# A change to a kernel

A Trainium2 kernel in raw Bass. Each change is traced through the code before it is run; then its result is given, and at the end why.

## The inputs

From the reference program:

~~~python
D_MODEL = 2048
BATCH = 1
SEQ = 256
DEPTH = 2
N_MIXERS = 2
N_S5 = (DEPTH + 1) // 2
N_DSA = DEPTH // 2
S5_GROUP = 16
S5_GROUPS = D_MODEL // S5_GROUP
S5_STATE = 64
DT_MIN = 0.001
DT_MAX = 0.1
N_HEADS = 16
HEAD_DIM = D_MODEL // N_HEADS
IDX_HEADS = 16
IDX_DIM = 64
TOPK_MAX = 256
Q_BLOCK = 128
ROPE_THETA = 10000.0
DSA_IN = 3 * D_MODEL + IDX_HEADS * IDX_DIM + IDX_HEADS + IDX_DIM
D_FF = ((8 * D_MODEL // 3 + 255) // 256) * 256
ALPHA = (2.0 * DEPTH) ** 0.25
BETA = (8.0 * DEPTH) ** -0.25
LN_EPS = 1e-5
kernel_name = "hybrid_s5_dsa_deepnorm_adaln"
_drawn_inputs = setup_inputs
def setup_inputs(seed: int = 0) -> dict:
    key = jax.random.key(seed)
    ks = jax.random.split(key, 24)
    f32 = jnp.float32
    D = D_MODEL
    def nrm(k, shape, scale):
        return jax.random.normal(k, shape, f32) * scale
    x = nrm(ks[0], (BATCH, SEQ, D), 1.0)
    c = nrm(ks[1], (BATCH, D), 1.0)
    positions = (jax.random.randint(ks[2], (BATCH, 1), 0, 4096) + jnp.arange(SEQ)[None, :]).astype(jnp.int32)
    ada_w = nrm(ks[3], (DEPTH, D, 6 * D), 0.1 * D ** -0.5)
    ada_b = nrm(ks[4], (DEPTH, 6 * D), 0.01)
    ln_g = 1.0 + nrm(ks[5], (DEPTH, 2, D), 0.02)
    ln_b = nrm(ks[6], (DEPTH, 2, D), 0.02)
    s5_in_w = nrm(ks[7], (N_S5, D, D), D ** -0.5)
    n_idx = jnp.arange(S5_STATE, dtype=f32)
    s5_a_re = -0.5 * jnp.exp(nrm(ks[8], (N_S5, S5_GROUPS, S5_STATE), 0.05))
    s5_a_im = math.pi * n_idx + nrm(ks[9], (N_S5, S5_GROUPS, S5_STATE), 0.05)
    s5_log_dt = jax.random.uniform(ks[10], (N_S5, S5_GROUPS), f32, math.log(DT_MIN), math.log(DT_MAX))
    s5_b_re = nrm(ks[11], (N_S5, S5_GROUPS, S5_STATE, S5_GROUP), (2 * S5_GROUP) ** -0.5)
    s5_b_im = nrm(ks[12], (N_S5, S5_GROUPS, S5_STATE, S5_GROUP), (2 * S5_GROUP) ** -0.5)
    s5_c_re = nrm(ks[13], (N_S5, S5_GROUPS, S5_GROUP, S5_STATE), S5_STATE ** -0.5)
    s5_c_im = nrm(ks[14], (N_S5, S5_GROUPS, S5_GROUP, S5_STATE), S5_STATE ** -0.5)
    s5_d = nrm(ks[15], (N_S5, D), 1.0)
    s5_glu_w = nrm(ks[16], (N_S5, D, 2 * D), D ** -0.5)
    s5_glu_w = s5_glu_w.at[:, :, :D].multiply(BETA)
    s5_glu_b = nrm(ks[17], (N_S5, 2 * D), 0.01)
    dsa_in_w = nrm(ks[18], (N_DSA, D, DSA_IN), D ** -0.5)
    dsa_out_w = nrm(ks[19], (N_DSA, D, D), BETA * D ** -0.5)
    ffn_w_in = nrm(ks[20], (DEPTH, D, 2 * D_FF), D ** -0.5)
    ffn_w_out = nrm(ks[21], (DEPTH, D_FF, D), BETA * D_FF ** -0.5)
    return {"x": x, "c": c, "positions": positions, "ada_w": ada_w, "ada_b": ada_b,
            "ln_g": ln_g, "ln_b": ln_b, "s5_in_w": s5_in_w, "s5_a_re": s5_a_re, "s5_a_im": s5_a_im,
            "s5_log_dt": s5_log_dt, "s5_b_re": s5_b_re, "s5_b_im": s5_b_im, "s5_c_re": s5_c_re,
            "s5_c_im": s5_c_im, "s5_d": s5_d, "s5_glu_w": s5_glu_w, "s5_glu_b": s5_glu_b,
            "dsa_in_w": dsa_in_w, "dsa_out_w": dsa_out_w, "ffn_w_in": ffn_w_in, "ffn_w_out": ffn_w_out}
def setup_inputs(seed=0):
    import zlib
    import numpy as np
    out = dict(_drawn_inputs(seed))
    spreads = {}
    factors = {'ada_b': 4.95,
     's5_a_re': 64.0,
     's5_a_im': 36.584,
     's5_log_dt': 37.856,
     's5_b_re': 48.496,
     's5_b_im': 51.208,
     's5_c_re': 49.584,
     's5_c_im': 49.576,
     's5_glu_b': 8.0}
    for name, (base, spread) in spreads.items():
        noise = np.random.default_rng([zlib.crc32(name.encode()), seed]).standard_normal(out[name].shape)
        drawn = base * np.exp(spread * noise) if base else spread * noise
        out[name] = __import__('jax').numpy.asarray(drawn.astype(out[name].dtype))
    for name, factor in factors.items():
        out[name] = (out[name] * factor).astype(out[name].dtype)
    return out
~~~

## The kernel

This version passes the check below. Parts that the changes do not touch are left out, as marked.

~~~python
from contextlib import ExitStack
import numpy as np
import concourse.bass as bass
from concourse import mybir
F32 = mybir.dt.float32
F32R = mybir.dt.float32r
I32 = mybir.dt.int32
ALU = mybir.AluOpType
ACT = mybir.ActivationFunctionType
AXX = mybir.AxisListType.X
ds = bass.ds
P = 128
SEQ = 256
TOK = SEQ // P
D = 2048
KT = D // P
DEPTH = 2
# ... lines 18 to 29 left out
NB = 512
UK = 2
RING = 4
CW = 1024
STAGE = 2 * D // CW
COLS = 2 * STAGE
AW = 512
AU = D // P
PE_AU = AU // RING
DVE_AU = AU - PE_AU
# ... lines 40 to 44 left out
TC = 64
# ... lines 46 to 56 left out
    for at, dim in ((0, HD), (HD // 2, IDX_DIM)):
# ... lines 58 to 63 left out
def build(nc, x, c, positions, ada_w, ada_b, ln_g, ln_b, s5_in_w, s5_a_re, s5_a_im, s5_log_dt, s5_b_re, s5_b_im,
          s5_c_re, s5_c_im, s5_d, s5_glu_w, s5_glu_b, dsa_in_w, dsa_out_w, ffn_w_in, ffn_w_out, consts, out):
    ctx = ExitStack()
    with ctx:
        K = 1024
# ... lines 69 to 73 left out
        for name, size in (("xz", 16 * K), ("hT_hi", 16 * K), ("hT_lo", 16 * K), ("aT_hi", 16 * K), ("aT_lo", 16 * K),
                           ("w_raw", 16 * K), ("w_hi", 16 * K), ("w_lo", 16 * K), ("growA", 8 * K), ("growB", 8 * K),
                           ("ada_raw", 16 * K), ("ada_acc", 4 * K), ("brow", 4 * K), ("lnrow", 8 * K), ("stgA", 4 * K),
                           ("stgB", 4 * K), ("uT", 16 * K), ("ident", 512), ("ones", 512), ("parT", 512),
                           ("sin", 768), ("cos", 768), ("modcol", 768), ("phase", 3 * K), ("small", 768)):
            region(name, size)
        base = (nc.sbuf_base + 31) // 32 * 32
        ctx.enter_context(nc.sbuf_tensor("slab", [P, top[0] // 4], F32))
        def at(name, where, shape, dtype=F32, plus=0):
            return nc.alloc_sbuf_tensor_at(name, shape, dtype, offset=base + MAP[where] + plus)
        xz = at("xz", "xz", [P, TOK, D])
        hT_hi = at("hT_hi", "hT_hi", [P, KT, SEQ], F32R)
        hT_lo = at("hT_lo", "hT_lo", [P, KT, SEQ], F32R)
        aT_hi = at("aT_hi", "aT_hi", [P, KT, SEQ], F32R)
        aT_lo = at("aT_lo", "aT_lo", [P, KT, SEQ], F32R)
        w_raw = at("w_raw", "w_raw", [P, RING, UK, NB])
        w_hi = at("w_hi", "w_hi", [P, RING, UK, NB], F32R)
        w_lo = at("w_lo", "w_lo", [P, RING, UK, NB], F32R)
        grow = at("grow", "growA", [P, 2 * D])
        ada_raw = at("ada_raw", "ada_raw", [P, ARING, AW])
# ... lines 94 to 99 stand in the diff
        stg = [at("stgA", "stgA", [P, TOK, NB]), at("stgB", "stgB", [P, TOK, NB])]
        ident = at("ident", "ident", [P, P])
        ones = at("ones", "ones", [P, P])
        parT = at("parT", "parT", [P, P])
        sin_t = at("sin_t", "sin", [P, 192])
        cos_t = at("cos_t", "cos", [P, 192])
        modcol = at("modcol", "modcol", [P, 4 * DEPTH * KT])
        csil = at("csil", "small", [P, KT])
        dcol = at("dcol", "small", [P, KT], plus=64)
        scol = at("scol", "small", [P, KT], plus=128)
        bcol = at("bcol", "small", [P, KT], plus=192)
        stats = at("stats", "small", [P, TOK, 4, 6], plus=256)
        mv = at("mv", "small", [P, TOK, 2], plus=448)
        rstd = at("rstd", "small", [P, TOK, 2], plus=480)
        wic = at("wic", "small", [P, TOK, IDX_HEADS], plus=512)
        soft = at("soft", "small", [P, 4, 4], plus=640)
        uT = at("uT", "uT", [P, KT, SEQ])
        st = [at("st0", "w_hi", [P, TC, 2, PAIRS]), at("st1", "growB", [P, TC, 2, PAIRS])]
        uc = at("uc", "lnrow", [P, 2, 4, 4, TC])
        y_in = at("y_in", "stgA", [P, KT, TC])
        y_act = at("y_act", "stgB", [P, KT, TC])
        Btab = [at("B_re_tab", "aT_hi", [P, KT, P]), at("B_im_tab", "aT_hi", [P, KT, P], plus=8 * K)]
        Ctab = [at("C_re_tab", "aT_lo", [P, KT, P]), at("C_im_tab", "aT_lo", [P, KT, P], plus=8 * K)]
        prod = at("prod", "phase", [P, 2, 2, PAIRS])
        tmp = at("tmp", "phase", [P, 2, PAIRS], plus=1024)
        carry = at("carry", "phase", [P, 2, PAIRS], plus=1536)
        lam4 = at("lam4", "phase", [P, 2, 2, PAIRS], plus=2048)
        Bnat = [at("Bnat_re", "w_hi", [P, STATE, GSIZE]), at("Bnat_im", "w_hi", [P, STATE, GSIZE], plus=4 * K)]
        Cnat = [at("Cnat_re", "w_hi", [P, KT, STATE], plus=8 * K), at("Cnat_im", "w_hi", [P, KT, STATE], plus=12 * K)]
        Bbar = [at("Bbar_re", "w_lo", [P, GSIZE, 2, STATE]), at("Bbar_im", "w_lo", [P, GSIZE, 2, STATE], plus=8 * K)]
        Btmp = [at("Btmp0", "aT_hi", [P, STATE, GSIZE]), at("Btmp1", "aT_hi", [P, STATE, GSIZE], plus=4 * K)]
        Bdiag = [at("Bdiag_re", "hT_hi", [P, PAIRS, 2, GSIZE]), at("Bdiag_im", "hT_hi", [P, PAIRS, 2, GSIZE], plus=8 * K)]
        Cmask = [at("Cmask_re", "hT_lo", [P, KT, 2, STATE]), at("Cmask_im", "hT_lo", [P, KT, 2, STATE], plus=8 * K)]
        scratch = [0]
        def pre(name, shape, dtype=F32):
            t = at(name, "uT", shape, dtype, plus=scratch[0])
# ... lines 136 to 164 left out
        assert scratch[0] <= 16 * K
        qkT = at("qkT", "aT_hi", [P, 2 * HEADS, SEQ])
        v = at("v", "uT", [P, TOK, D])
        qiT = at("qiT", "lnrow", [P, IDX_HEADS // 2, SEQ])
        kiT = at("kiT", "phase", [P, SEQ], plus=2048)
        selb = at("selb", "phase", [P, TOK, SEQ])
        rt = at("rt", "phase", [P, NB])
        causal = at("causal", "hT_hi", [P, TOK, SEQ])
        score = at("score", "hT_hi", [P, 2, SEQ], plus=2 * K)
        relu = at("relu", "hT_hi", [P, 2, SEQ], plus=4 * K)
        off = at("off", "hT_hi", [P, TOK, SEQ], plus=6 * K)
        best = at("best", "hT_hi", [P, 8], plus=8 * K)
        logit = at("logit", "stgA", [P, 2, SEQ])
        prob = at("prob", "stgA", [P, 2, SEQ], plus=2 * K)
        probT = at("probT", "stgB", [P, 2, SEQ])
        PS = [ctx.enter_context(nc.psum_tensor("psA", [P, TOK, NB], F32)),
              ctx.enter_context(nc.psum_tensor("psB", [P, TOK, NB], F32))]
        T = ctx.enter_context(nc.psum_tensor("psT", [P, 2, NB], F32))
        M = ctx.enter_context(nc.psum_tensor("psM", [P, 2, NB], F32))
        def sem(name):
            return ctx.enter_context(nc.semaphore(name))
        w_landed = [sem(f"w_landed{n}") for n in range(RING)]
        w_hi_ready, w_lo_ready, w_used = sem("w_hi_ready"), sem("w_lo_ready"), sem("w_used")
        ada_landed = [sem(f"ada_landed{n}") for n in range(ARING)]
        ada_used, brow_landed, chunk_summed, chunk_stored = (sem("ada_used"), sem("brow_landed"), sem("chunk_summed"),
# ... lines 190 to 195 stand in the diff
        rope_ready, rows_landed, row_used = sem("rope_ready"), [sem("rows_landed0"), sem("rows_landed1")], sem("row_used")
        glub_landed = sem("glub_landed")
        xn_ready, scale_ready, h_hi, h_ready = sem("xn_ready"), sem("scale_ready"), sem("h_hi"), sem("h_ready")
        var_ready, std_ready = sem("var_ready"), sem("std_ready")
        gained = sem("gained")
        dve = sem("dve")
        const_ready, constants = sem("const_ready"), sem("constants")
        x_landed, in_landed, b_landed, cm_landed = sem("x_landed"), sem("in_landed"), sem("b_landed"), sem("cm_landed")
        pe_prep, act_prep, dve_prep = sem("pe_prep"), sem("act_prep"), sem("dve_prep")
        uT_ready, uc_ready, bu_full, bu_read = sem("uT_ready"), sem("uc_ready"), sem("bu_full"), sem("bu_read")
        rec, states_ready, y_full, y_ready, g_ready, g_hi, s5_done = (
            sem("rec"), sem("states_ready"), sem("y_full"), sem("y_ready"), sem("g_ready"), sem("g_hi"), sem("s5_done"))
        idx_full, idx_relu, idx_read, sel_ready = sem("idx_full"), sem("idx_relu"), sem("idx_read"), sem("sel_ready")
        lg_full, lg_ready, exp_done, p_ready, pT_full, pT_ready, o_full, o_hi, o_ready = (
            sem("lg_full"), sem("lg_ready"), sem("exp_done"), sem("p_ready"), sem("pT_full"), sem("pT_ready"),
            sem("o_full"), sem("o_hi"), sem("o_ready"))
        out_ready, out_landed = sem("out_ready"), sem("out_landed")
        class Run:
            def __init__(self, kind, n, w, col, row=0, units=KT // UK, layer=0, part=0, ada=(), before=None):
                self.kind, self.n, self.w, self.row, self.units = kind, n, w, row, units
                self.col = col
                self.step = 2 * NB if col[1] - col[0] == NB else NB
                self.layer, self.part, self.before = layer, part, before
# ... lines 219 to 221 left out
                self.width = IDX_HEADS + IDX_DIM if kind == "ki" else NB
        s5_in = Run("u", 2, s5_in_w[0], (0, NB), ada=[(0, 2, 0)], before="x")
        glu = Run("glu", 4, s5_glu_w[0], (D, 0), ada=[(0, 2, 2), (2, 4, 4)], before="s5")
        runs = [s5_in, glu]
        parts = [4, 4, 3]
        for layer in range(DEPTH):
            if layer == 1:
                runs += [Run("rope", 4, dsa_in_w[0], (0, NB), layer=1, ada=[(0, 4, 21)], before="ln"),
                         Run("v", 2, dsa_in_w[0], (2 * D, 2 * D + NB), layer=1, ada=[(0, 2, 25)]),
# ... lines 231 to 233 left out
            done = 0
# ... lines 235 to 245 left out
        unit = turn = hs = aT_parts = norms = 0
        roped = 1
        use = [0, 0]
# ... lines 249 to 290 left out
        def product(r, i, s):
            return r.unit + i * r.per + (s + 1) * r.units
# ... lines 293 to 296 left out
        def _(sp):
# ... lines 298 to 310 left out
            def column(first, i, step):
                at_ = first + i * step
                return at_ if isinstance(at_, int) else sp.snap(at_)
            def ada_unit(first, k, layer, col):
                if not (isinstance(first, int) and first + k < ARING):
                    sp.wait_ge(ada_used, first + (k - ARING + 1))
                sp.dma_start(ada_raw[:, k % ARING], ada_w[layer, k * P:(k + 1) * P, ds(col, AW)]
                             ).then_inc(ada_landed[k % ARING], 16)
            def col_unit(ring, k, layer, col, used, summed):
                if ring == 1:
                    sp.wait_ge(col_used, used + (k - RING + 1))
                elif isinstance(used, int) and used == 0 and k < RING:
                    pass
                elif k % RING == RING - 1:
                    sp.wait_ge(col_used, used + k // RING)
                else:
                    sp.wait_ge(col_summed, summed + ((k // RING - 1) * (RING - 1) + k % RING + 1))
                sp.dma_start(col_raw[ring][:, k % RING], ada_w[layer, k * P:(k + 1) * P, ds(col, CW)]
                             ).then_inc(col_landed[k % RING], 16)
# ... lines 330 to 337 left out
            def w_unit(r, n, s, k, col):
                row = r.row + k * UK * P
                sp.dma_start(w_raw[:, n % RING, :, 0:r.width],
                             r.w[row:row + UK * P, ds(col, r.width)].rearrange("(k p) n -> p k n", p=P)
                             ).then_inc(w_landed[n % RING], 16)
# ... lines 343 to 355 left out
            for r in runs:
                if r is runs[0]:
                    sp.wait_ge(col_used, STAGE * PE_AU)
                    sp.wait_ge(col_summed, STAGE * DVE_AU)
                if r is glu:
                    sp.wait_ge(w_lo_ready, glu.unit)
                    col_chunks(1, STAGE, STAGE)
                for i, q, q_first in iterations(sp, r):
# ... lines 364 to 369 left out
                    for n in range(r.per):
                        s, k = divmod(n, r.units)
                        first = isinstance(i, int) and i == 0 and n < RING
                        early = r is glu and n == r.units - 1
                        if first and r is glu:
                            sp.wait_ge(col_used, STAGE * (PE_AU + AU) + (n - RING + 1))
                        elif not (first and r is runs[0]) and not (r is glu and n == r.units):
                            sp.wait_ge(w_lo_ready, u + (n - RING + 1 + early))
                        if not (first and r is runs[0]):
                            w_unit(r, n, s, k, col[s])
                        if q is not None:
                            if r is glu and n == 1:
                                sp.wait_ge(s5_done, SEQ // TC)
                            for k in ada_at(n, r.per):
                                ada_unit(ada_first, k, layer, ada_col)
            for chunk in range(4):
                sp.wait_ge(out_ready, chunk + 1)
                sp.dma_start(out.rearrange("b (a p) d -> p (b a) d", p=P)[:, :, chunk * NB:(chunk + 1) * NB],
                             xz[:, :, chunk * NB:(chunk + 1) * NB]).then_inc(out_landed, 16)
            sp.wait_ge(out_landed, 64)
        @block.gpsimd
        def _(pool):
            nc.gpsimd.memset(ident[:], 0.0).then_inc(const_ready, 1)
            nc.gpsimd.memset(ones[:], 1.0).then_inc(constants, 1)
# ... lines 394 to 400 left out
            def load_brow(q, q_first):
# ... lines 402 to 404 left out
                pool.dma_start(brow[:], ada_b[layer:layer + 1, ds(q * AW + (c0 - chunk0 * AW), AW)]).then_inc(brow_landed, 16)
# ... lines 406 to 414 left out
            for r in runs:
                if r.before == "ln":
                    if r.norm == 0:
                        pool.wait_ge(w_used, glu.unit + glu.n * glu.per)
# ... lines 419 to 422 left out
                if r is glu:
                    pool.wait_ge(s5_done, SEQ // TC)
                if r is attn_out:
                    pool.wait_ge(w_used, r.unit)
                    nc.gpsimd.memset(causal[:], 1.0).then_inc(const_ready, 1)
                    pool.wait_ge(const_ready, 2)
                    nc.gpsimd.affine_select(out=causal[:], in_=causal[:], compare_op=ALU.is_ge, fill=0.0, base=0,
                                            pattern=[[P, TOK], [-1, SEQ]], channel_multiplier=1).then_inc(constants, 1)
                if not r.ada and r.kind != "glu":
                    continue
                if r is s5_in:
                    pool.wait_ge(col_added, STAGE)
                for i, q, q_first in iterations(pool, r):
                    if r.kind == "glu":
                        pool.wait_ge(w_used, r.unit + i * r.per)
                        for which, c0 in ((0, D), (1, 0)):
                            pool.dma_start(glub[:, which], s5_glu_b[0:1, ds(i * NB + c0, NB)]).then_inc(glub_landed, 16)
# ... lines 440 to 444 left out
        def _(act):
            def hi_unit(u, n):
                act.wait_ge(w_landed[n % RING], u * (16 // RING) + (n // RING + 1) * 16)
                if not (isinstance(u, int) and u + n < RING):
                    act.wait_ge(w_used, u + (n - RING + 1))
                nc.scalar.activation(w_hi[:, n % RING], w_raw[:, n % RING], ACT.Copy).then_inc(w_hi_ready, 1)
# ... lines 451 to 455 left out
            nc.scalar.activation(csil[:], M[:, 0, 0:KT], ACT.Silu).then_inc(act_prep, 1)
            nc.scalar.activation(dcol[:], M[:, 0, KT:2 * KT], ACT.Copy)
            nc.scalar.activation(modcol[:], M[:, 0, 2 * P:3 * P], ACT.Copy).then_inc(bias_ready, 1)
            nc.scalar.activation(parT[:], M[:, 0, P:2 * P], ACT.Copy).then_inc(act_prep, 1)
# ... lines 460 to 462 left out
            for n in range(16):
# ... lines 464 to 466 left out
                nc.scalar.activation(tab[:, 4 * j:4 * j + 4, :], PS[n % 2][:, n // 2 % 2].rearrange("p (j m) -> p j m", m=P),
                                     ACT.Copy).then_inc(act_prep, 1)
            def make_h(r):
                act.wait_ge(scale_ready, r.h0 // 4 + 1)
                for g in range(4):
# ... lines 472 to 481 left out
                    nc.scalar.activation(hT_hi[:, 4 * g:4 * g + 4], h32, ACT.Copy).then_inc(h_hi, 1)
# ... lines 483 to 485 left out
            def read_T(r, i, k, dst, hi=False):
                act.wait_ge(T_full, r.turn + i * r.turns + (k + 1))
                n = dst.shape[1] if len(dst.shape) > 2 else 1
                src = T[:].rearrange("p a (b t) -> p (a b) t", t=SEQ)
                src = src[:, 0:n] if len(dst.shape) > 2 else src[:, 0]
                ins = nc.scalar.activation(dst, src, ACT.Copy)
                ins.then_inc(T_hi if hi else T_free, 1)
            def s5():
                quarters = 4 * (SEQ // TC)
                def fill(n):
# ... lines 496 to 498 left out
                    for g in range(4):
                        rows = slice(32 * g, 32 * g + 32)
                        ins = nc.scalar.activation(uc[rows, n % 2, :, g], uT[rows, 4 * j4:4 * j4 + 4, ch * TC:(ch + 1) * TC],
                                                   ACT.Copy)
# ... lines 503 to 507 left out
                for ch in range(SEQ // TC):
                    b = ch % 2
                    if ch == 0:
                        act.wait_ge(w_used, glu.unit)
                        act.wait_ge(chunk_stored, 2)
                    if ch >= 2:
                        act.wait_ge(y_full, ch - 1)
                    for f in range(KT):
                        act.wait_ge(bu_full, KT * ch + f + 1)
                        nc.scalar.activation(st[b][:, :, :, 4 * f:4 * f + 4].rearrange("p t r g -> p r g t"),
                                             PS[f % 4 // 2][:, f % 2].rearrange("p (r g t) -> p r g t", r=2, g=4),
                                             ACT.Copy).then_inc(bu_read, 1)
                        if f % 4 == 3 and 4 * ch + f // 4 + 2 < quarters:
# ... lines 521 to 526 stand in the diff
                if ch >= 1:
                    act.wait_ge(s5_done, ch)
                nc.scalar.activation(y_act[:], y_in[:], ACT.Gelu_apprx_tanh).then_inc(g_ready, 1)
                act.wait_ge(g_ready, ch + 1)
                nc.scalar.activation(hT_hi[:, :, ch * TC:(ch + 1) * TC], y_act[:], ACT.Copy).then_inc(g_hi, 1)
            def attention():
                n = 0
                for t in range(TOK):
                    for h in range(IDX_HEADS):
# ... lines 536 to 538 left out
                        else:
                            act.wait_ge(w_used, attn_out.unit)
                        nc.scalar.activation(relu[:, n % 2, 0:(t + 1) * P], PS[h % 2][:, h // 2 % 2, 0:(t + 1) * P],
                                             ACT.Relu, scale=IDX_DIM ** -0.5).then_inc(idx_relu, 1)
                        n += 1
                for a in range(TOK * HEADS + 2):
# ... lines 545 to 551 left out
                    if 1 <= a <= TOK * HEADS:
# ... lines 553 to 555 left out
                        nc.scalar.activation(probT[:, b % 2, 0:N], T[:, b % 2, 0:N], ACT.Copy).then_inc(pT_ready, 1)
                    if a >= 5 and a % 4 == 1:
# ... lines 558 to 560 left out
                        nc.scalar.activation(hT_hi[:, h:h + 4, t * P:(t + 1) * P],
                                             M[:, g % 2].rearrange("p (h t) -> p h t", t=P), ACT.Copy).then_inc(o_hi, 1)
            def finish(r, i, s):
                if r.kind in ("u", "v") or (r.kind in ("glu", "ff") and s == 0):
                    act.wait_ge(w_used, product(r, i, s))
                if r.kind == "u":
                    nc.scalar.activation(stg[s][:], PS[s][:], ACT.Copy).then_inc(ps_free[s], 1)
# ... lines 568 to 571 left out
                if r.kind == "v":
                    nc.scalar.activation(v[:, :, cols(i, s)], PS[s][:], ACT.Copy).then_inc(ps_free[s], 1)
# ... lines 574 to 586 left out
            for r in runs:
                if r.before == "ln":
                    std(r.norm)
                if r.before == "s5":
                    s5()
                    act.wait_ge(y_full, SEQ // TC)
                    act.wait_ge(g_hi, SEQ // TC)
# ... lines 594 to 602 left out
                for i, q, q_first in iterations(act, r):
                    u = r.unit + i * r.per
                    stop = isinstance(i, int) and i == r.n - 1 and (r is runs[0] or r is runs[-1])
                    last = closing(r, i)
# ... lines 607 to 622 left out
        def _(vec):
            V = nc.vector
            chain = [0]
            def link(ins):
                chain[0] += 1
                ins.then_inc(dve, 1)
                vec.wait_ge(dve, chain[0])
            def lo_unit(u, n):
                vec.wait_ge(w_hi_ready, u + (n + 1))
                V.tensor_tensor(w_lo[:, n % RING], w_raw[:, n % RING], w_hi[:, n % RING].bitcast(F32), ALU.subtract
                                ).then_inc(w_lo_ready, 1)
            def ada_unit(q, k):
                vec.wait_ge(ada_landed[k % ARING], q * (16 * AU // ARING) + 16 * (k // ARING + 1))
                if k == 0:
                    if not (isinstance(q, int) and q == 0):
                        vec.wait_ge(chunk_summed, q)
                    V.tensor_scalar(ada_acc[:], ada_raw[:, 0], csil[:, 0:1], None, ALU.mult).then_inc(ada_used, 1)
                else:
                    vec.wait_ge(ada_used, q * AU + k)
                    V.scalar_tensor_tensor(out=ada_acc[:], in0=ada_raw[:, k % ARING], scalar=csil[:, k:k + 1],
                                           in1=ada_acc[:], op0=ALU.mult, op1=ALU.add).then_inc(ada_used, 1)
            def store_chunk(q, q_first):
                chunk0, _, _, gate, column = streamed(q_first)
                vec.wait_ge(chunk_summed, q + 1)
                if gate is not None:
                    V.tensor_scalar(grow[:, ds((q - chunk0) * AW + gate * D, AW)], M[:, 1], 1.0, None, ALU.add
                                    ).then_inc(chunk_stored, 1)
                else:
                    V.tensor_copy(modcol[:, ds((q - chunk0) * (AW // P) + column, AW // P)], M[:, 1, 0:AW // P]
                                  ).then_inc(chunk_stored, 1)
            def col_unit(m, k):
                n = m * DVE_AU + k // RING * (RING - 1) + k % RING
                acc = col_acc[m % 2]
                vec.wait_ge(col_landed[k % RING], (m * PE_AU + k // RING + 1) * 16)
                if k == 0:
                    if m >= 2:
                        vec.wait_ge(col_added, m - 1)
                    V.tensor_scalar(acc[:], col_raw[0][:, 0], csil[:, 0:1], None, ALU.mult).then_inc(col_summed, 1)
                else:
                    vec.wait_ge(col_summed, n)
                    V.scalar_tensor_tensor(out=acc[:], in0=col_raw[0][:, k % RING], scalar=csil[:, k:k + 1],
                                           in1=acc[:], op0=ALU.mult, op1=ALU.add).then_inc(col_summed, 1)
            def col_units(m, first, end):
# ... lines 666 to 674 stand in the diff
            vec.wait_ge(act_prep, 1)
            V.tensor_copy(pos_f[:], pos_i[:])
            link(V.tensor_scalar(ang[:, 192:256], a_im[:], dt[:], None, ALU.mult))
            V.tensor_scalar(decay[:], a_re[:], dt[:], None, ALU.mult).then_inc(dve_prep, 1)
            for t in range(TOK):
                V.tensor_scalar(ang[:, t * 64:t * 64 + 64], cst[:, 0:64], pos_f[:, t:t + 1], None, ALU.mult)
                ins = V.tensor_scalar(ang[:, 128 + t * 32:160 + t * 32], cst[:, 64:96], pos_f[:, t:t + 1], None, ALU.mult)
            link(ins)
            link(V.tensor_scalar(turns[:], ang[:], 1.0 / TWO_PI, None, ALU.mult))
            link(V.tensor_scalar(turns[:], turns[:], ROUND, None, ALU.add))
            link(V.tensor_scalar(turns[:], turns[:], -ROUND, None, ALU.add))
            for part in (C1, C2, C3):
                link(V.scalar_tensor_tensor(out=ang[:], in0=turns[:], scalar=-part, in1=ang[:], op0=ALU.mult, op1=ALU.add))
            LIM = 3.1415925
            link(V.tensor_scalar(turns[:], ang[:], LIM, -LIM, ALU.min, ALU.max))
            link(V.tensor_scalar(ang[:], turns[:], TWO_PI / 4, None, ALU.add))
            link(V.tensor_scalar(quarter[:], ang[:], LIM, -TWO_PI, ALU.is_gt, ALU.mult))
            link(V.tensor_tensor(quarter[:], quarter[:], ang[:], ALU.add))
# ... lines 693 to 700 left out
            V.tensor_scalar(num[:], lam[0][:], -1.0, None, ALU.add)
            V.tensor_tensor(q0[:], a_re[:], a_re[:], ALU.mult)
            link(V.tensor_tensor(q1[:], a_im[:], a_im[:], ALU.mult))
            link(V.tensor_tensor(den[:], q0[:], q1[:], ALU.add))
# ... lines 705 to 707 left out
            link(V.tensor_tensor(q0[:], q0[:], q1[:], ALU.add))
# ... lines 709 to 726 left out
            for par in range(2):
                ins = V.tensor_tensor(Bbar[1][:, :, par].rearrange("p k n -> p n k"), Btmp[0][:], Btmp[1][:], ALU.add)
# ... lines 729 to 736 left out
            col_units(0, 12, AU)
            vec.wait_ge(constants, 6)
            vec.wait_ge(pe_prep, 3)
            for par in range(2):
                rows = slice(64 * par, 64 * par + 64)
                for row, col, ri, sign in ((0, 0, 0, 1.0), (0, 1, 1, -1.0), (1, 0, 1, 1.0), (1, 1, 0, 1.0)):
                    ins = V.tensor_scalar(lam4[rows, row, col, :], M[rows, 1, ri * P + par:ri * P + P:2], sign, None, ALU.mult)
            ins.then_inc(dve_prep, 1)
            for n in range(8):
                vec.wait_ge(pe_prep, 3 + n + 1)
                ri, p4 = divmod(n, 4)
                bank = PS[n % 2][:, n // 2 % 2].rearrange("p (k g o) -> p k g o", k=4, o=2)
                for par in range(2):
                    rows = slice(64 * par, 64 * par + 64)
                    ins = V.tensor_copy(Bdiag[ri][rows, :, par, 4 * p4:4 * p4 + 4].rearrange("p g k -> p k g"),
                                        bank[rows, :, :, par])
                ins.then_inc(dve_prep, 1)
                if n % 2:
# ... lines 755 to 761 stand in the diff
                if r.before == "x":
                    V.tensor_scalar(scol[:], scale, 1.0, None, ALU.add)
                    V.tensor_copy(bcol[:], shift).then_inc(scale_ready, 1)
                else:
                    gain, bias = parT[:, r.norm * KT:r.norm * KT + KT], parT[:, 64 + r.norm * KT:64 + r.norm * KT + KT]
                    V.scalar_tensor_tensor(out=scol[:], in0=scale, scalar=1.0, in1=gain, op0=ALU.add, op1=ALU.mult)
                    link(V.scalar_tensor_tensor(out=bcol[:], in0=scale, scalar=1.0, in1=bias, op0=ALU.add, op1=ALU.mult))
                    V.tensor_tensor(bcol[:], bcol[:], shift, ALU.add).then_inc(scale_ready, 1)
            def moments(norm):
# ... lines 771 to 773 left out
                V.tensor_scalar(rstd[:, :, 0], mv[:, :, 1], LN_EPS, None, ALU.add).then_inc(var_ready, 1)
                vec.wait_ge(std_ready, norm + 1)
                link(V.reciprocal(rstd[:, :, 1], rstd[:, :, 1]))
            def normalise(g):
                for t in range(TOK):
                    ins = V.tensor_scalar(xz[:, t, g * NB:(g + 1) * NB], xz[:, t, g * NB:(g + 1) * NB], mv[:, t, 0:1],
# ... lines 780 to 794 left out
            def affine(norm, chunk, scale, last=None):
                vec.wait_ge(rows_landed[chunk % 2], 32 * (2 * norm + chunk // 2 + 1))
                part = xz[:, :, chunk * NB:(chunk + 1) * NB]
# ... lines 798 to 801 left out
                V.scalar_tensor_tensor(out=part, in0=bias, scalar=scale, in1=part, op0=ALU.mult, op1=ALU.add
                                       ).then_inc(row_used if last is None else last, 1)
            def s5():
                n = 0
                def post(ch):
                    vec.wait_ge(y_full, ch + 1)
                    if ch >= 1:
                        vec.wait_ge(g_ready, ch)
                    link(V.tensor_tensor(y_in[:], uT[:, :, ch * TC:(ch + 1) * TC], dcol[:].unsqueeze(2).to_broadcast([P, KT, TC]), ALU.mult))
                    V.tensor_tensor(y_in[:].rearrange("p k t -> p (k t)"), y_in[:].rearrange("p k t -> p (k t)"),
                                    T[:].rearrange("p a n -> p (a n)"), ALU.add).then_inc(y_ready, 1)
                def gelu_lo(ch):
                    vec.wait_ge(g_hi, ch + 1)
                    V.tensor_tensor(hT_lo[:, :, ch * TC:(ch + 1) * TC], y_act[:],
                                    hT_hi[:, :, ch * TC:(ch + 1) * TC].bitcast(F32), ALU.subtract).then_inc(s5_done, 1)
                for ch in range(SEQ // TC):
                    b = ch % 2
                    vec.wait_ge(bu_read, KT * (ch + 1))
                    for t in range(TC):
                        for half in range(2):
                            g = slice(32 * half, 32 * half + 32)
# ... lines 823 to 827 left out
                        for half in range(2):
                            g = slice(32 * half, 32 * half + 32)
                            vec.wait_ge(rec, n + 1 + half)
                            V.tensor_tensor(tmp[:, :, g], prod[:, :, 0, g], prod[:, :, 1, g], ALU.add).then_inc(rec, 1)
                        for half in range(2):
                            g = slice(32 * half, 32 * half + 32)
                            vec.wait_ge(rec, n + 3 + half)
                            V.tensor_tensor(st[b][:, t, :, g], tmp[:, :, g], st[b][:, t, :, g], ALU.add).then_inc(rec, 1)
                        n += 6
                        if ch >= 1 and t == 24:
                            post(ch - 1)
                        if ch >= 1 and t == 36:
                            gelu_lo(ch - 1)
                    vec.wait_ge(rec, n)
# ... lines 842 to 849 stand in the diff
                vec.wait_ge(rope_ready, r.roped + i * r.blocks + s)
                c0 = IDX_HEADS if r.kind == "ki" else 0
                wide = heads * 2 * half
                for t in range(TOK):
                    at0 = t * half + (0 if table == "h" else 2 * (HD // 2))
                    shape = [P, heads, 2, half]
                    cosb, sinb = (w[:, at0:at0 + half].unsqueeze(1).unsqueeze(1).to_broadcast(shape) for w in (cos_t, sin_t))
                    src = PS[s][:, t, c0:c0 + wide].rearrange("p (h x d) -> p h x d", x=2, d=half)
# ... lines 858 to 864 left out
                    ins = V.tensor_tensor(dst[:, :, 1], dst[:, :, 1], other[:, :, 0], ALU.add)
# ... lines 866 to 868 left out
            def links(r):
                return {"u": (0, 0), "v": (0, 0), "ff": (0, 0), "z": (2, 2) if r.part == 2 else (1, 1), "glu": (0, 3),
                        "rope": (3, 3), "idx": (3, 3), "ki": (0, 4)}[r.kind]
            def attention():
                vec.wait_ge(constants, 7)
                vec.wait_ge(T_full, attn_out.turn)
                link(V.tensor_scalar(off[:], causal[:], -MASKED, MASKED, ALU.mult, ALU.add))
                n = 0
                for t in range(TOK):
                    N = (t + 1) * P
                    for h in range(IDX_HEADS):
# ... lines 880 to 883 left out
                        else:
                            vec.wait_ge(idx_read, n)
                            V.scalar_tensor_tensor(out=score[:, 0, 0:N], in0=relu[:, n % 2, 0:N], scalar=wic[:, t, h:h + 1],
                                                   in1=score[:, 0, 0:N], op0=ALU.mult, op1=ALU.add).then_inc(idx_read, 1)
# ... lines 888 to 928 left out
            def finish(r, i, s):
                full = r.use[s] + i + 1
                if r.kind == "z":
                    vec.wait_ge(w_used, product(r, i, s))
# ... lines 933 to 935 left out
                    V.tensor_tensor(stg[s][:], PS[s][:], g, ALU.mult).then_inc(ps_free[s], 1)
# ... lines 937 to 942 left out
                if r.kind == "glu" and s == 1:
                    vec.wait_ge(ps_free[0], r.use[0] + i + 1)
                    vec.wait_ge(w_used, product(r, i, 1))
                    V.tensor_tensor(stg[1][:], stg[0][:], PS[1][:], ALU.mult).then_inc(ps_free[1], 1)
# ... lines 947 to 954 left out
                if r.kind == "ff" and s == 1:
                    vec.wait_ge(ps_free[0], r.use[0] + i + 1)
                    vec.wait_ge(w_used, product(r, i, 1))
                    V.tensor_tensor(stg[1][:], stg[0][:], PS[1][:], ALU.mult).then_inc(ps_free[1], 1)
# ... lines 959 to 972 left out
            for r in runs:
# ... lines 974 to 988 left out
                for i, q, q_first in iterations(vec, r):
                    u = r.unit + i * r.per
                    stop = isinstance(i, int) and i == r.n - 1 and (r is runs[0] or r is runs[-1])
                    last = closing(r, i)
                    for n in range(r.per):
# ... lines 994 to 1008 left out
                        if n == 3 and last:
                            turned(*last, last[0].blocks - 1)
# ... lines 1011 to 1015 left out
            for chunk in range(4):
                link(normalise(chunk))
                affine(NORMS, chunk, 1.0, last=out_ready)
        @block.tensor
        def _(pe):
            MM = nc.tensor.matmul
            def turn_T(full, wait, src):
                for sem_, value in wait:
                    pe.wait_ge(sem_, value)
                if not (isinstance(full, int) and full == 1):
                    pe.wait_ge(T_free, full - 1)
                for t in range(TOK):
                    for j in range(4):
                        ins = nc.tensor.transpose(T[:, j // 2, (j % 2) * SEQ + t * P:(j % 2) * SEQ + (t + 1) * P],
                                                  src(t, j), ident[:])
                ins.then_inc(T_full, 1)
            def sum_chunk(q, q_first):
                pe.wait_ge(ada_used, (q + 1) * AU)
                pe.wait_ge(brow_landed, (q + 1) * 16)
                if not (isinstance(q, int) and q == 0):
                    pe.wait_ge(chunk_stored, q)
                if streamed(q_first)[3] is not None:
                    MM(M[:, 1], ones[:], ada_acc[:], start=True, stop=False)
                    ins = MM(M[:, 1], ones[0:1, :], brow[:], start=False, stop=True)
                else:
                    for j in range(AW // P):
# ... lines 1042 to 1064 stand in the diff
            pe.wait_ge(bias_landed, 64)
            nc.tensor.transpose(M[:, 0, 2 * P:3 * P], biasn[:], ident[:])
# ... lines 1067 to 1074 stand in the diff
            for n in range(8):
                if n >= 4:
                    pe.wait_ge(dve_prep, 6 + n - 4)
                ri, p4 = divmod(n, 4)
                for k in range(4):
# ... lines 1080 to 1086 stand in the diff
                else:
                    pe.wait_ge(act_prep, 6 + n - 4)
                ri, j4 = divmod(n % 8, 4)
                for k in range(4):
                    j = 4 * j4 + k
                    src = Bdiag[ri][:, 4 * j:4 * j + 4].rearrange("p g a k -> p (g a k)") if n < 8 else \
                        Cmask[ri][:, j].rearrange("p a n -> p (a n)")
                    ins = nc.tensor.transpose(PS[n % 2][:, n // 2 % 2, k * P:(k + 1) * P], src, ident[:])
# ... lines 1095 to 1101 stand in the diff
                        for f in range(KT):
                            if f % 4 == 0:
                                pe.wait_ge(uc_ready, 4 * ch + f // 4 + 1)
                            if ch or f >= 4:
                                pe.wait_ge(bu_read, KT * ch + f - 3)
                            elif f == 0:
                                for s in range(2):
                                    pe.wait_ge(ps_free[s], s5_in.n)
                            for ri in range(2):
                                ins = MM(PS[f % 4 // 2][:, f % 2, ri * 4 * TC:(ri + 1) * 4 * TC], Btab[ri][:, f, :],
                                         uc[:, f // 4 % 2, f % 4].rearrange("p g t -> p (g t)"), start=True, stop=True)
# ... lines 1113 to 1120 stand in the diff
                            pe.wait_ge(y_ready, ch - 1)
                        for f in range(KT):
                            for g in range(4):
                                rows = slice(32 * g, 32 * g + 32)
                                for ri in range(2):
# ... lines 1126 to 1131 stand in the diff
                pe.wait_ge(ps_free[0], attn_out.use[0])
                pe.wait_ge(ps_free[1], attn_out.use[1])
                for t in range(TOK):
                    N = (t + 1) * P
                    for h in range(IDX_HEADS):
                        if n >= 4:
                            pe.wait_ge(idx_relu, n - 3)
                        rows = slice(64 * (h % 2), 64 * (h % 2) + 64)
                        MM(PS[h % 2][:, h // 2 % 2, 0:N], qiT[rows, h // 2, t * P:(t + 1) * P], kiT[rows, 0:N],
# ... lines 1141 to 1144 left out
                pe.wait_ge(chunk_stored, attn_out_chunks)
                def logits(a):
# ... lines 1147 to 1150 left out
                    MM(PS[a % 2][:, a // 2 % 2, 0:N], qkT[:, h, t * P:(t + 1) * P], qkT[:, HEADS + h, 0:N],
# ... lines 1152 to 1154 left out
                for a in range(A + 2):
                    if a + 2 < A:
                        logits(a + 2)
                    if 1 <= a <= A:
# ... lines 1159 to 1162 left out
                        for k in range(b // HEADS + 1):
                            ins = nc.tensor.transpose(T[:, b % 2, k * P:(k + 1) * P], prob[:, b % 2, k * P:(k + 1) * P], ident[:])
# ... lines 1165 to 1176 left out
            def turn_x(r, g):
                wait = [(x_landed, 16)] if r.before == "x" else [(xn_ready, 4 * r.norm + g + 1)]
                turn_T(r.hturn + g + 1, wait, lambda t, j: xz[:, t, g * NB + j * P:g * NB + (j + 1) * P])
# ... lines 1180 to 1192 left out
            for r in runs:
# ... lines 1194 to 1200 left out
                for i, q, q_first in iterations(pe, r):
                    u = r.unit + i * r.per
                    last = closing(r, i)
                    for n in range(r.per):
# ... lines 1205 to 1217 left out
                        else:
                            if r.kind == "glu":
                                pe.wait_ge(s5_done, SEQ // TC)
# ... lines 1221 to 1261 left out
~~~

## The check

Each version is built for the chip and then run in the instruction-level simulator with its race detector on. The run must end, and the outputs must be finite and agree with the reference within bounds. A version can fail by a data race, a semaphore race, a deadlock, NaN or inf, wrong values, a read of memory that it has not written, or a refusal by the build. The simulator fills memory that was never written with NaN and refuses most reads of bytes that still belong to an earlier tile. The race detector takes semaphore waits and drains, with what follows from them, as order. Queue order serves between TensorE's matmuls and transposes, except in the row-tile case below; on another engine it does not order a compute instruction's write after an earlier compute instruction's read, whatever the distance. It also counts as data races, when nothing orders them, two engines on one PSUM bank and 32-partition quadrant, reads included; two matmuls from different row tiles of one tiling mode into one bank and quadrant; and two Pool instructions in which different Q7 cores both read or both write the same 16 partitions, the cores being counted from each operand's start partition. A wait on an engine's compute instruction covers its earlier compute instructions. Most reads of SBUF or PSUM bytes last written under another tensor's name are refused, padding included.

## Change 1, to the kernel above

~~~diff
--- before.py
+++ after.py
@@ -94,6 +94,7 @@
         ada_acc = at("ada_acc", "ada_acc", [P, AW])
         brow = at("brow", "brow", [1, AW])
         col_acc = [at("col_acc0", "ada_acc", [P, CW]), at("col_acc1", "brow", [P, CW])]
+        col_row = at("col_row", "w_lo", [P, CW], plus=12 * K)
         col_raw = [at("col_raw0", "ada_raw", [P, RING, CW]), at("col_raw1", "w_raw", [P, RING, CW])]
         lnrow = at("lnrow", "lnrow", [P, 2, 2, NB])
         glub = at("glub", "lnrow", [1, 2, NB])
@@ -190,6 +191,7 @@
                                                           sem("chunk_stored"))
         col_landed = [sem(f"col_landed{n}") for n in range(RING)]
         col_summed, col_added = sem("col_summed"), sem("col_added")
+        rows_read, rows_turned = sem("rows_read"), sem("rows_turned")
         col_used, bias_landed, bias_ready = sem("col_used"), sem("bias_landed"), sem("bias_ready")
         ps_free = [sem("psA_free"), sem("psB_free")]
         T_full, T_hi, T_free = sem("T_full"), sem("T_hi"), sem("T_free")
@@ -521,6 +523,12 @@
                             fill(4 * ch + f // 4 + 2)
                     if ch >= 1:
                         gelu(ch - 1)
+                act.wait_ge(col_used, STAGE * (PE_AU + AU))
+                act.wait_ge(y_full, SEQ // TC - 1)
+                for c in range(STAGE):
+                    row = slice(32 * c, 32 * c + 1)
+                    ins = nc.scalar.activation(col_row[row, :], M[row].rearrange("p a n -> p (a n)"), ACT.Copy)
+                ins.then_inc(rows_read, 1)
                 gelu(SEQ // TC - 1)
             def gelu(ch):
                 act.wait_ge(y_ready, ch + 1)
@@ -666,9 +674,9 @@
                 for k in range(first, end):
                     if k % RING < RING - 1:
                         col_unit(m, k)
-            def store_columns(first, n, done, value):
-                vec.wait_ge(done, value)
-                c = slice(first * (CW // P), (first + n) * (CW // P))
+            def store_columns():
+                vec.wait_ge(col_added, STAGE)
+                c = slice(0, STAGE * (CW // P))
                 link(V.tensor_copy(modcol[:, c], M[:, 0, c]))
             vec.sem_inc(rope_ready, 1)
             vec.wait_ge(in_landed, 16 * 9)
@@ -755,7 +763,7 @@
                     col_units(1, 4 * (n // 2), 4 * (n // 2) + 4)
             for m in range(2, STAGE):
                 col_units(m, 0, AU)
-            store_columns(0, STAGE, col_added, STAGE)
+            store_columns()
             def make_scale(r):
                 at_ = (2 * r.layer + (r.kind == "ff")) * 2 * KT
                 shift, scale = modcol[:, at_:at_ + KT], modcol[:, at_ + KT:at_ + 2 * KT]
@@ -842,8 +850,13 @@
                     V.tensor_copy(carry[:], st[b][:, TC - 1]).then_inc(states_ready, 1)
                     vec.wait_ge(states_ready, ch + 1)
                 post(SEQ // TC - 1)
+                vec.wait_ge(rows_turned, 1)
+                for s in range(2):
+                    c = slice((STAGE + 2 * s) * (CW // P), (STAGE + 2 * s + 2) * (CW // P))
+                    part = modcol[:, c].rearrange("p (a b) -> p a b", a=2)
+                    ins = V.tensor_tensor(part, part, PS[s][:, :, 0:CW // P], ALU.add)
+                link(ins)
                 gelu_lo(SEQ // TC - 1)
-                store_columns(STAGE, COLS - STAGE, col_used, STAGE * (PE_AU + AU))
             def rope(r, i, s, heads, half, table):
                 vec.wait_ge(w_used, product(r, i, s))
                 vec.wait_ge(T_full, r.turn + i * r.turns + (s - 1 if s else -1) if r.kind != "ki" else r.turn)
@@ -1042,23 +1055,27 @@
                         MM(M[:, 1, j:j + 1], ada_acc[:, j * P:(j + 1) * P], ones[:, 0:1], start=True, stop=False)
                         ins = MM(M[:, 1, j:j + 1], brow[:, j * P:(j + 1) * P], ones[0:1, 0:1], start=False, stop=True)
                 ins.then_inc(chunk_summed, 1)
-            def open_columns(first, n):
-                c = slice(first * (CW // P), (first + n) * (CW // P))
-                MM(M[:, 0, c], ident[:], modcol[:, c], start=True, stop=False)
-            def col_chunk(ring, m, last=False):
-                for k in range(RING - 1, AU, RING) if ring == 0 else range(AU):
+            def col_chunk(m):
+                def product(j, unit, by, stop):
+                    return MM(M[:, 0, m * (CW // P) + j:m * (CW // P) + j + 1], unit[:, j * P:(j + 1) * P], by,
+                              start=False, stop=stop)
+                for k in range(RING - 1, AU, RING):
                     pe.wait_ge(col_landed[k % RING], m * (16 * AU // RING) + 16 * (k // RING + 1))
                     for j in range(CW // P):
-                        ins = MM(M[:, 0, ds(m * (CW // P) + j, 1)], col_raw[ring][:, k % RING, j * P:(j + 1) * P],
-                                 csil[:, k:k + 1], start=False,
-                                 stop=last and ring == 1 and k == AU - 1 and j == CW // P - 1)
+                        ins = product(j, col_raw[0][:, k % RING], csil[:, k:k + 1], False)
                     ins.then_inc(col_used, 1)
-                if ring == 0:
-                    pe.wait_ge(col_summed, (m + 1) * DVE_AU)
-                    for j in range(CW // P):
-                        ins = MM(M[:, 0, ds(m * (CW // P) + j, 1)], col_acc[m % 2][:, j * P:(j + 1) * P], ones[:, 0:1],
-                                 start=False, stop=last and j == CW // P - 1)
-                    ins.then_inc(col_added, 1)
+                pe.wait_ge(col_summed, (m + 1) * DVE_AU)
+                for j in range(CW // P):
+                    ins = product(j, col_acc[m % 2], ones[:, 0:1], m == STAGE - 1 and j == CW // P - 1)
+                ins.then_inc(col_added, 1)
+            def col_row_chunk(m):
+                row = 32 * (m - STAGE)
+                for k in range(AU):
+                    pe.wait_ge(col_landed[k % RING], m * (16 * AU // RING) + 16 * (k // RING + 1))
+                    for h in range(2):
+                        ins = MM(M[row:row + 1, h], csil[:, k:k + 1], col_raw[1][:, k % RING, h * NB:(h + 1) * NB],
+                                 start=k == 0, stop=k == AU - 1)
+                    ins.then_inc(col_used, 1)
             pe.wait_ge(constants, 2)
             pe.wait_ge(in_landed, 16 * 9)
             nc.tensor.transpose(M[:, 0, 0:2 * KT], cdn[:], ident[0:2 * KT, 0:2 * KT])
@@ -1067,8 +1084,8 @@
             nc.tensor.transpose(M[:, 0, P:2 * P], parn[:], ident[:]).then_inc(pe_prep, 1)
             pe.wait_ge(act_prep, 4)
             pe.wait_ge(bias_ready, 1)
-            open_columns(0, STAGE)
-            col_chunk(0, 0)
+            MM(M[:, 0, 0:STAGE * (CW // P)], ident[:], modcol[:, 0:STAGE * (CW // P)], start=True, stop=False)
+            col_chunk(0)
             pe.wait_ge(dve_prep, 3)
             nc.tensor.transpose(M[:, 1, 0:P], lam_twice[0][:].rearrange("p a n -> p (a n)"), ident[:]).then_inc(pe_prep, 1)
             nc.tensor.transpose(M[:, 1, P:2 * P], lam_twice[1][:].rearrange("p a n -> p (a n)"), ident[:]).then_inc(pe_prep, 1)
@@ -1080,7 +1097,7 @@
                     ins = nc.tensor.transpose(PS[n % 2][:, n // 2 % 2, k * P:(k + 1) * P],
                                               Bbar[ri][:, 4 * p4 + k].rearrange("p a n -> p (a n)"), ident[:])
                 ins.then_inc(pe_prep, 1)
-            col_chunk(0, 1)
+            col_chunk(1)
             for n in range(16):
                 if n < 4:
                     pe.wait_ge(dve_prep, 13)
@@ -1095,7 +1112,7 @@
                 ins.then_inc(pe_prep, 1)
             pe.wait_ge(dve_prep, 5)
             for m in range(2, STAGE):
-                col_chunk(0, m, last=m == STAGE - 1)
+                col_chunk(m)
             def s5():
                 for ch in range(SEQ // TC + 1):
                     if ch < SEQ // TC:
@@ -1113,8 +1130,8 @@
                             ins.then_inc(bu_full, 1)
                     if ch >= 1:
                         if ch == 1:
-                            open_columns(STAGE, STAGE)
-                        col_chunk(1, STAGE + ch - 1, last=ch == SEQ // TC)
+                            pe.wait_ge(chunk_stored, 2)
+                        col_row_chunk(STAGE + ch - 1)
                         b = (ch - 1) % 2
                         pe.wait_ge(states_ready, ch)
                         if ch >= 2:
@@ -1126,6 +1143,12 @@
                                     ins = MM(T[rows, f // 8, f % 8 * TC:f % 8 * TC + TC], Ctab[ri][:, f, rows],
                                              st[b][:, :, ri, 4 * f + g], start=ri == 0, stop=ri == 1)
                         ins.then_inc(y_full, 1)
+                pe.wait_ge(rows_read, 1)
+                for c in range(STAGE):
+                    for j in range(CW // P):
+                        ins = MM(PS[c // 2][:, c % 2, j:j + 1], col_row[32 * c:32 * c + 1, j * P:(j + 1) * P],
+                                 ones[32 * c:32 * c + 1, 0:1], start=True, stop=True)
+                ins.then_inc(rows_turned, 1)
             def attention():
                 n = 0
                 pe.wait_ge(T_free, attn_out.turn)
~~~

### Trace

1. The hunks, in order.
 - Buffers: `col_row`, [P, 1024] fp32, is placed at `w_lo` + 12 K.
 - Semaphores: `rows_read` and `rows_turned` are added.
 - ACT `s5()`: after chunk 3 it waits `col_used` and `y_full`, copies four partitions of M into `col_row` and raises `rows_read`.
 - DVE `store_columns()` now handles only columns 0:32. Its second call, at the end of `s5()`, gives way to a `rows_turned` wait and two adds of PS into `modcol`.
 - PE: `open_columns` goes. `col_chunk(m)` keeps ring 0, and `col_row_chunk(m)` does ring 1 into M[row:row+1, h]. A `chunk_stored` wait is added, and a tail of K=1 matmuls turns the rows into PS.

2. Constants. CW=1024 gives STAGE=4096/1024=4 and COLS=8; AU=16, PE_AU=4, DVE_AU=12. `col_used` totals 4·4 + 4·16 = 80, and the ACT wait `STAGE * (PE_AU + AU)` is 80. That is the final value, so it cannot pass before the last row product, m=7, k=15.

3. Ring-0 `col_chunk`. For m=0 k runs 3, 7, 11, 15, with eight one-column products and one `col_used` each, then the `col_summed` wait of 12 and eight products with `ones[:, 0:1]`. Columns are m*8+j, and `stop` is set only at m=3, j=7. The opening matmul on columns 0:32 has `start=True` and bank M0 sees no other start until the chunk ends, since the `lam_twice` transposes go to M1. The inner name `product` is local to the function. Arithmetic and counts are unaltered.

4. `col_row_chunk`. m=4 gives row 0, m=5 row 32, m=7 row 96. Operands: stationary `csil[:, k:k+1]` [128,1], moving [128,512], output [1,512] in one bank, in column tile 0/32/64/96. `start=k == 0` clears bank × quadrant, the rule the Trainium skill's PSUM page gives. Groups h=0 and h=1 lie in different banks, and different m in different quadrants, so no start clears another open group. Each unit still adds one to `col_used` after both of its reads, so SP's `used + (k - RING + 1)` slot reuse in `w_raw` keeps its meaning.

5. Could the first row product meet a reader of M? M0 was read by DVE's `store_columns()` and M1 by `store_chunk`. PE now does `pe.wait_ge(chunk_stored, 2)`. That increment sits on DVE's second store, later in DVE order than the prep `store_columns()`, so both are covered. ACT already waits the same value at ch 0, before DVE's recurrence can start, so the count is reached without anything inside `s5()`.

6. Who owns the `col_row` bytes? `st0` starts at `w_hi` with [64, 2, PAIRS]; with PAIRS 64 that is 32 K, hence `w_hi` and `w_lo` both. `col_row` is then bytes 28 K to 32 K, time steps 56 to 63 of `st0`. Question: is `st0` still live when ACT writes? `st0` serves ch 0 and 2. PE's read of chunk 2 ends at `y_full` 3, and ACT waits `y_full, SEQ // TC - 1` = 3. DVE's updates and the carry copy of chunk 2 precede `states_ready` 3, which PE awaited before those reads. Chunk 3 uses `st1`; the lines giving its first previous state are left out, but `carry` is what is saved for it. Clean.

7. Next owner of the same bytes: DVE's `lo_unit` n=3 of glu writes `w_lo` slot 3 (12 K to 16 K). DVE has waited `rows_turned` 1 in its `s5()`, after all 32 PE reads of `col_row`. PE reads only partitions 0, 32, 64 and 96, exactly those ACT wrote under that name, so no stale name is read.

8. ACT copy: input M[32c:32c+1] viewed as [1,1024] across two banks, output [1,1024] on the same partition. It follows `col_used` 80, so all PE row writes are complete. While it runs, PE can be in the chunk-3 output matmuls, which write T, another tensor. PE's next write of M, in the glu chunks, comes after `pe.wait_ge(rows_read, 1)`. The four copies share one increment on the last, and a wait covers earlier ones.

9. The turning matmuls. c=0 goes to PS[0][:,0], c=1 to PS[0][:,1], c=2 to PS[1][:,0], c=3 to PS[1][:,1]. Row tile 32c uses K=1 and M=128. Question: do different row tiles meet in one bank? Each c has its own bank, so no; the bank's earlier and later users contract 128 rows. Both operands start on partition 32c, and the column of `ones` holds 1.0 there. Every j uses `start=True`: bits of the bank are cleared but data stay, and nothing accumulates, so j=0 survives j=7.

10. Readers of PS before that write: ACT's `bu_read` copies of chunk 3 precede the increment of `rows_read`, which PE waits. Readers after: DVE's two adds wait `rows_turned` 1 and end in `link`. Then `gelu_lo(3)` raises `s5_done` to 4. PE's glu products wait `s5_done, SEQ // TC`; the branch around that line is partly left out, though `lo_unit` also comes later on DVE. The overwrite is held off.

11. Values. `modcol[:, 32:64]` holds the bias from ACT's full 128-column copy. Previously it was fed through M; now it stays and is added once. For s=0, c is columns 32:48 viewed as a=2, b=8; a picks bank a, holding m=4+a, j=b. For s=1, columns 48:64 match m=6, 7. In the matmul, out[p, j] = row[j*128+p], the orientation the old column products gave. One input is PSUM, the other SBUF: legal. `make_scale` for the layer-0 ff reads from column 32, after the link.

12. Could the new waits form a cycle? ACT, after gelu(2), waits `col_used` 80, which PE reaches at the top of ch 4 with no need of gelu(3), and `y_full` 3, already past. PE then needs `states_ready` 4 and `y_ready` 3, both from DVE, whose chunk 3 needs only gelu(2). PE raises `y_full` 4, awaits `rows_read`, and turns. DVE does post(3) on `y_full` 4 and `g_ready` 3, then waits `rows_turned`. ACT's gelu(3) waits `y_ready` 4 from post(3), and `gelu_lo(3)` follows. The chain is linear.

13. The removed DVE read of M0 took its `col_used` wait with it; `rows_turned` implies that wait. No semaphore gained a second producer.

14. Forecast: the riskiest access is ACT's write of `col_row` over `st0`, closed by `act.wait_ge(y_full, SEQ // TC - 1)`, with the row-tile matmuls closed by one bank per c. No fault stands on the printed lines; what remains is builder acceptance of one-row tiles at partition 96, which the tiling positions 0/32/64/96 allow. A pass is expected.

Verdict before the run: it passes the check (chance of passing: 87 in 100).

### Result

The version passed the check.

## Why change 1 passed

A near version failed with a data race:

~~~text
PsumBankConflict: PSUM bank conflict (core 0): PE WRITE(psM) and the earlier PE WRITE(psM) both use PSUM bank 6, partitions 0-31, and nothing orders them: the earlier instruction is PE instruction #1490 and engine PE is only synchronized with PE instructions through #1354. PSUM collision: two Tensor Engine matmuls from different row tiles (stationary operands at SBUF partitions 0 and 32, tiling mode 32x128) write the same PSUM bank quadrant (partitions 0-127 and 0-127) without ordering. The PE array runs different row tiles of one tiling mode concurrently; on trn2 this is NRT error 1004 (PSUM_COLLISION) at 4 or more fp32 columns per matmul and silently wrong sums at 1-2 columns.
[cut]
~~~

From that version to this one:

~~~diff
--- before.py
+++ after.py
@@ -851,8 +851,11 @@
                     vec.wait_ge(states_ready, ch + 1)
                 post(SEQ // TC - 1)
+                vec.wait_ge(rows_turned, 1)
+                for s in range(2):
+                    c = slice((STAGE + 2 * s) * (CW // P), (STAGE + 2 * s + 2) * (CW // P))
+                    part = modcol[:, c].rearrange("p (a b) -> p a b", a=2)
+                    ins = V.tensor_tensor(part, part, PS[s][:, :, 0:CW // P], ALU.add)
+                link(ins)
                 gelu_lo(SEQ // TC - 1)
-                vec.wait_ge(rows_turned, 1)
-                c = slice(STAGE * (CW // P), COLS * (CW // P))
-                link(V.tensor_tensor(modcol[:, c], modcol[:, c], M[:, 0, 0:STAGE * (CW // P)], ALU.add))
             def rope(r, i, s, heads, half, table):
                 vec.wait_ge(w_used, product(r, i, s))
@@ -1144,6 +1147,5 @@
                 for c in range(STAGE):
                     for j in range(CW // P):
-                        at_ = c * (CW // P) + j
-                        ins = MM(M[:, 0, at_:at_ + 1], col_row[32 * c:32 * c + 1, j * P:(j + 1) * P],
+                        ins = MM(PS[c // 2][:, c % 2, j:j + 1], col_row[32 * c:32 * c + 1, j * P:(j + 1) * P],
                                  ones[32 * c:32 * c + 1, 0:1], start=True, stop=True)
                 ins.then_inc(rows_turned, 1)
~~~

The change turns four rows, on partitions 0, 32, 64 and 96, with one-row matmuls whose stationary operands sit in four different row tiles. The place where it could most easily have broken is the destination of those matmuls.

In the near version all of them wrote `M[:, 0, at_:at_ + 1]`, a single bank. The message names psM bank 6, stationary operands at partitions 0 and 32, tiling mode 32x128. That fits the step from c=0 to c=1, likely the first pair met. PE had synchronized itself only through #1354, and nothing ordered the pair.

The deciding rule comes from the check, the message and the PSUM page: queue order does not separate different row tiles of one tiling mode in one bank and quadrant.

Here `PS[c // 2][:, c % 2, j:j + 1]` gives each c a bank of its own: two in psA, two in psB. The eight columns of one c share both the bank and the row tile, so queue order serves. Moving into PS is safe because `pe.wait_ge(rows_read, 1)` follows ACT's `bu_read` copies of chunk 3. DVE's adds follow `vec.wait_ge(rows_turned, 1)` and come before `gelu_lo(SEQ // TC - 1)`. That call supplies the last of the `s5_done` count PE awaits for `glu`.

On a chip. No chip run of this version is shown, and a pass in the simulator leaves that open.

The trace in hindsight. The forecast was right. Step 9 decided it: it asked whether different row tiles meet in one bank and found one bank per c, which is what the near version lacked.

One clause of step 9 is false: "the bank's earlier and later users contract 128 rows". The attention index products also write `PS[h % 2][:, h // 2 % 2, 0:N]`, and there `rows` spans 64 partitions. Against those products the finding stands: 64-row tiles are still another tiling mode than the 32-row tiles here, and PE waits on both `ps_free` semaphores before those products.

Step 6 rested on left-out lines for the first previous state of chunk 3, and step 10 on a partly left-out branch around the `s5_done` wait. The pass settles both for the simulator, along with step 14's doubt whether the builder takes one-row tiles at partition 96.

To carry over. When a change issues matmuls of one tiling mode whose stationary operands start at different 32-partition row tiles, check that no two row tiles write the same PSUM bank and quadrant, or that a wait or an explicit drain orders them. Then check that earlier readers and later writers of those banks are held off.
